# A change to a kernel

A Trainium2 kernel in raw Bass. Each change is traced through the code before it is run; then its result is given, and at the end why.

## The inputs

From the reference program:

~~~python
D_MODEL = 1024
BATCH = 1
SEQ = 512
DEPTH = 1
MLA_HEADS = 8
MLA_NOPE = 64
MLA_ROPE = 32
MLA_V = 64
MLA_Q_LORA = 512
MLA_KV_LORA = 256
DIL_HEADS = 8
DIL_HEAD_DIM = 64
DIL_PATTERNS = ((128, 1), (512, 4), (2048, 16))
DIL_WIDTH = DIL_HEADS * DIL_HEAD_DIM
MIX_WIDTH = MLA_HEADS * MLA_V + DIL_WIDTH
IN_COLS = MLA_Q_LORA + MLA_KV_LORA + MLA_ROPE + 3 * DIL_WIDTH
SPLITS = (MLA_Q_LORA,
          MLA_Q_LORA + MLA_KV_LORA,
          MLA_Q_LORA + MLA_KV_LORA + MLA_ROPE,
          MLA_Q_LORA + MLA_KV_LORA + MLA_ROPE + DIL_WIDTH,
          MLA_Q_LORA + MLA_KV_LORA + MLA_ROPE + 2 * DIL_WIDTH)
D_FF = 2816
CONV_WIDTH = 3
ROPE_THETA = 10000.0
EPS = 1e-6
Q_BLOCK = 128
NEG_INF = -1e30
DEPTH_2 = 2
MIX_WIDTH_2 = D_MODEL
DA_WIDTH = MIX_WIDTH_2 // 2
SC_WIDTH = MIX_WIDTH_2 // 4
LRU_WIDTH = MIX_WIDTH_2 - DA_WIDTH - SC_WIDTH
DA_HEAD_DIM = 64
DA_HEADS = DA_WIDTH // (2 * DA_HEAD_DIM)
NUM_BUCKETS = 32
MAX_DISTANCE = 128
SUBLN_EPS = 1e-5
SC_KERNEL = 3
def setup_inputs(seed=0):
    out = dict(first_inputs(seed))
    for name, value in second_inputs(seed + 1).items():
        if name != "x":
            out[name + "_2"] = value
    return out
def setup_inputs(seed=0):
    import zlib
    import numpy as np
    out = dict(_drawn_inputs(seed))
    spreads = {}
    factors = {'g_mix_norm': 5.883,
     'g_q_lat': 8.0,
     'g_kv_lat': 3.434,
     'g_mla_q_nope': 8.0,
     'g_mla_q_pe': 8.0,
     'g_mla_k_nope': 8.0,
     'g_mla_k_pe': 8.0,
     'g_dil_q': 8.0,
     'g_dil_k': 8.0,
     'b_conv': 4.054,
     'ffn1_norm_2': 4.244,
     'lam_k1_2': 5.199,
     'lam_k2_2': 8.0,
     'subln_gain_2': 20.081,
     'lru_conv_b_2': 113.392,
     'lru_ba_2': 200.0,
     'lru_bx_2': 200.0,
     'ffn2_norm_2': 6.284,
     'final_norm_2': 20.871,
     'lru_wa_2': 28.008,
     'lru_lambda_2': 25.312,
     'lru_conv_w_2': 8.0,
     'lru_wx_2': 8.0}
    for name, (base, spread) in spreads.items():
        noise = np.random.default_rng([zlib.crc32(name.encode()), seed]).standard_normal(out[name].shape)
        drawn = base * np.exp(spread * noise) if base else spread * noise
        out[name] = __import__('jax').numpy.asarray(drawn.astype(out[name].dtype))
    for name, factor in factors.items():
        out[name] = (out[name] * factor).astype(out[name].dtype)
    return out
~~~

## The kernel

This version passes the check below. Parts that the changes do not touch are left out, as marked.

~~~python
from contextlib import ExitStack
import math
import numpy as np
import concourse.bass as bass
from concourse import mybir
from concourse.alu_op_type import AluOpType as ALU
ACT = mybir.ActivationFunctionType
F32 = mybir.dt.float32
F32R = mybir.dt.float32r
I32 = mybir.dt.int32
P = 128
S = 512
D = 1024
DT = D // P
FF = 2816
FT = FF // P
HALF = FT // 2
UB = 16
# ... lines 19 to 21 left out
U_ADA, U_IN1, U_QB, U_KVB, U_O = 24, 10, 2, 1, 4
# ... lines 23 to 45 left out
COL, NCOL = column_plan()
# ... lines 47 to 57 left out
        self.per, self.marks, self.used, self.late = {}, {}, set(), ()
class Program:
# ... lines 60 to 86 left out
    def resolve_at(self, name, top, engine):
        for depth in range(top, -1, -1):
            if name in self.scopes[depth]:
                return self.scopes[depth][name]
            if depth:
                L = self.loops[depth - 1]
# ... lines 93 to 104 left out
    def wait(self, engine, *waits, apart=True):
        if self.dry:
            for w in waits:
                if not isinstance(w, Token):
                    self.resolve(w, engine)
            return
        e, latest = self.eng[engine], {}
        self.sem("spare_" + engine)
        for w in waits:
            for t in ([w] if isinstance(w, Token) else self.resolve(w, engine)):
                v = self.value(t)
                key = (t.sem, not isinstance(v, int), tuple(id(L) for L in t.loops if L.open))
                first = self.value(t) if isinstance(v, int) else self.first_turn(t)
                if key not in latest or latest[key][0] < first:
                    latest[key] = (first, v)
        by_register, waited = False, set()
        for (sem, register, _), (first, v) in sorted(latest.items(), key=lambda kv: kv[0][1]):
            if register:
                if sem in waited:
                    e.sem_inc(self.sem("spare_" + engine), 1)
                waited.add(sem)
                assert first > 0, (engine, sem, first)
                by_register = True
            elif v <= self.known.get((engine, sem), 0):
                continue
            else:
                self.known[engine, sem] = v
            e.wait_ge(self.sem(sem), v)
        if by_register and apart:
            e.sem_inc(self.sem("spare_" + engine), 1)
    def run(self, engine, make, *waits, sem=None, by=1, mark=None, apart=False):
        name = sem or engine
        self.sem(name)
        self.wait(engine, *waits, apart=apart or engine == "pool")
# ... lines 139 to 145 left out
    def mark(self, name, *tokens):
        self.scopes[-1][name] = list(tokens)
    def pe(self, make, *waits, **kw):
        return self.run("pe", make, *waits, **kw)
    def act(self, make, *waits, **kw):
        return self.run("act", make, *waits, **kw)
    def dve(self, make, *waits, **kw):
        return self.run("dve", make, *waits, **kw)
    def pool(self, make, *waits, **kw):
        return self.run("pool", make, *waits, **kw)
# ... lines 156 to 158 left out
    def loop(self, n, body, late=()):
        L, start, dry = Loop(n), dict(self.count), self.dry
        for real in ((False,) if dry else (False, True)):
            self.loops.append(L)
            self.scopes.append({})
            if not real:
                self.dry, L.i = True, 0
                body(0)
                self.dry = dry
                L.per = {k: v - start.get(k, 0) for k, v in self.count.items() if v != start.get(k, 0)}
                L.marks = dict(self.scopes[-1])
                for k in self.count:
                    self.count[k] = start.get(k, 0)
            else:
                self.loops.pop()
                scope = self.scopes.pop()
                L.i = 0
                left = sorted((e, n) for e, n in L.used if n in L.marks and not self.covered(L, n, e))
                L.late = tuple(u for u in late if u in left)
                for engine in sorted({e for e, _ in left}):
                    self.wait(engine, *(n for e, n in left if e == engine and (e, n) not in L.late))
                self.loops.append(L)
                self.scopes.append(scope)
                with self.nc.Fori(0, n) as i:
                    L.i = i
                    body(i)
            scope = self.scopes.pop()
            self.loops.pop()
            if not real and not dry:
                continue
        L.open = False
        for k, v in L.per.items():
            self.count[k] = start.get(k, 0) + n * v
        self.scopes[-1].update(scope)
def build(nc, wstream, x_in, pos_in, cols_in, layer_in, const_in, strip_in, bucket_in, rel_in, lru_in, y_out):
    scratch = nc.dram_tensor("bias_by_distance", (8, 640), F32, kind="Internal").ap()
    strips_dram = nc.dram_tensor("bias_strips", (8, P, S), F32, kind="Internal").ap()
    with ExitStack() as ctx:
# ... lines 197 to 208 left out
        ahi = place("ahi", [P, DT, S], F32R)
        alo = place("alo", [P, DT, S], F32R)
        big = top[0]
        hhi = place("hhi", [P, FT, S], F32R)
        hlo = place("hlo", [P, FT, S], F32R)
        def region(name, tile, shape, dt=F32):
            return place(name, shape, dt, at=big + int(tile * TILE))
# ... lines 216 to 222 left out
        sq = [place(f"sq{s}", [P, S]) for s in range(2)]
        tmp = [place(f"tmp{s}", [P, S]) for s in range(4)]
        rstd = place("rstd", [P, S])
        ps = ctx.enter_context(nc.psum_tensor("ps", [P, 8, S], F32))
        def C(name, w=P):
            return const[:, CONST[name]:CONST[name] + w]
        def col(name, j=0):
            return cols[:, COL[name] + j:COL[name] + j + 1]
# ... lines 231 to 234 left out
        EPS, SUB_EPS, HALF_PI = (small[:, n:n + 1] for n in range(3))
# ... lines 236 to 241 left out
        for e in ("act", "dve", "pe", "sp", "pool"):
            k.wait(e, Token("start", 1, ()), t_small)
# ... lines 244 to 249 left out
        k.sem("hi"), k.sem("use")
# ... lines 251 to 265 left out
        def split():
# ... lines 267 to 270 left out
            k.act(lambda e: e.activation(whi[s][:], raw[r][:], ACT.Copy), loaded,
                  *([count("use", g - 1)] if g >= 2 else []), sem="hi")
            k.dve(lambda e: e.tensor_tensor(wlo[s][:], raw[r][:], whi[s][:].bitcast(F32), ALU.subtract),
                  count("hi", g + 1), sem=f"free{r}")
# ... lines 275 to 279 left out
        def product(blocks, first=(), inputs=None, last_part=True):
            u = k.count["use"]
            s = u % 2
            v = u + ahead[s]
            if k.dry and inputs:
                k.wait("pe", *(inputs.values() if isinstance(inputs, dict) else inputs))
            def make(e):
                ins, seen = None, {blocks[0][-1]}
                for b, out, m, rhi, rlo, start, stop, n in blocks:
                    if inputs and n not in seen:
                        seen.add(n)
                        k.wait("pe", inputs[n])
                    ins = mm3(e, out, s, b, m, rhi, rlo, start, stop)
                return ins
            if inputs:
                first = [*first, inputs[blocks[0][-1]]]
            if last_part:
                k.pe(make, count(f"free{v % 2}", v // 2 + 1), *first, sem="use")
                split()
                return count("use", u + 1)
            return k.pe(make, count(f"free{v % 2}", v // 2 + 1), *first)
        def bank(b, m=P, n=S, lo=0):
            return ps[lo:lo + m, b, 0:n]
        def hilo(dst_hi, dst_lo, src, *waits, shift=None, mark=None):
            if shift is None:
                t1 = k.act(lambda e: e.activation(dst_hi(), src, ACT.Copy), *waits)
                t2 = k.dve(lambda e: e.tensor_tensor(dst_lo(), src, dst_hi().bitcast(F32), ALU.subtract), t1)
            else:
                t1 = k.act(lambda e: e.activation(dst_hi(), src, ACT.Identity, bias=shift), *waits)
                t2 = k.dve(lambda e: e.scalar_tensor_tensor(dst_lo(), src, shift, dst_hi().bitcast(F32),
# ... lines 310 to 313 left out
        def norm(src, n, width, gain, shift=None, dst=0, out=None, ready=(), clear=()):
            for j in range(n):
                t = k.act(lambda e: e.activation(sq[j % 2][:], src(j), ACT.Square), f"sq{j % 2}", *ready)
                k.pe(lambda e: e.matmul(bank(7), C("ones"), sq[j % 2][:], start=(j == 0), stop=(j == n - 1)),
                     t, "bank7", t_const, mark=f"sq{j % 2}")
            t = k.act(lambda e: e.activation(rstd[:], bank(7), ACT.Sqrt, bias=EPS, scale=1.0 / width),
                      f"sq{(n - 1) % 2}", "rstd", mark="bank7")
            t_r = k.dve(lambda e: e.reciprocal(rstd[:], rstd[:]), t)
            tokens = []
            for j in range(n):
                if out is not None:
                    t = k.dve(lambda e: e.scalar_tensor_tensor(out(j), src(j), gain(j), rstd[:], ALU.mult, ALU.mult),
                              t_r, *clear)
                    tokens.append(t)
                    continue
                b = j % 2
                t = k.dve(lambda e: e.scalar_tensor_tensor(tmp[b][:], src(j), gain(j), rstd[:], ALU.mult, ALU.mult),
                          t_r, f"tmp{b}")
                tokens.append(hilo(lambda: ahi[:, dst + j, :], lambda: alo[:, dst + j, :], tmp[b][:], t, *clear,
                                   shift=shift(j) if shift else None, mark=f"tmp{b}"))
            k.mark("rstd", t)
            return tokens
        def unit_of(banks, tokens=None, parts=None):
            parts = parts or (lambda kt: (ahi[:, kt, :], alo[:, kt, :]))
            return product([(kt * 2 + m, bank(banks[m]), P, *parts(kt), kt == 0, kt == DT - 1, kt)
                            for kt in range(DT) for m in range(2)], [f"bank{b}" for b in banks], tokens)
# ... lines 340 to 343 left out
        def wide(tokens, n_units, evac, after_first=None, parts=None):
            def chunk(c, j, tokens=None):
                banks = (2 * (c % 2), 2 * (c % 2) + 1)
                t = unit_of(banks, tokens, parts=parts)
                if tokens and c == 0 and after_first:
                    after_first()
                evac(j, banks, t)
                k.mark(f"a{c}", last("dve"))
            for c in range(2):
                chunk(c, 2 * c, tokens)
            if n_units == 4:
                for c in range(2):
                    chunk(c, 4 + 2 * c)
            elif n_units >= 6:
                k.loop(n_units // 2 - 1, lambda i: [chunk(c, i * 4 + (4 + 2 * c)) for c in range(2)])
            if n_units % 2:
                chunk(0, 2 * n_units - 2)
        def into(dst):
            def evac(j, banks, t):
                k.act(lambda e: e.activation(one(dst, j), bank(banks[0]), ACT.Copy), t, mark=f"bank{banks[0]}")
                k.dve(lambda e: e.tensor_copy(one(dst, j + 1), bank(banks[1])), t, mark=f"bank{banks[1]}")
            return evac
        def into_scaled(dst):
            def evac(j, banks, t):
                for m in range(2):
                    k.dve(lambda e: e.tensor_tensor(one(dst, j + m), bank(banks[m]), rstd[:], ALU.mult), t, "rstd",
                          mark=f"bank{banks[m]}")
            return evac
        def one(dst, j, rows=P, lo=0):
            if isinstance(j, int):
                return dst[lo:lo + rows, j, :]
            return dst[lo:lo + rows, bass.ds(j, 1), :].rearrange("p a n -> p (a n)")
        def clear_sum():
            k.dve(lambda e: e.memset(rstd[:], 0.0), "rstd", last("dve"), mark="sum")
        def residual(scale, gain=None):
            def evac(j, banks, t):
                for m in range(2):
                    tx = k.dve(lambda e: e.scalar_tensor_tensor(one(x, j + m), bank(banks[m]), scale(j + m), one(x, j + m),
                                                                ALU.mult, ALU.add), t, mark=f"bank{banks[m]}")
                    if gain:
                        split_input(j + m, gain, tx)
                    tq = k.act(lambda e: e.activation(sq[m][:], one(x, j + m), ACT.Square), tx, f"sq{m}", apart=True)
                    ts = k.dve(lambda e: e.tensor_tensor(rstd[:], rstd[:], sq[m][:], ALU.add), tq, "sum", mark="sum")
                    k.mark(f"sq{m}", ts)
            return evac
        def split_input(j, gain, t):
            t = k.act(lambda e: e.activation(one(ahi, j), one(x, j), ACT.Copy, scale=gain(j)), t, "ahi_read",
                      apart=True)
# ... lines 392 to 397 left out
        def down(scale, gain):
            clear_sum()
            def body(i):
                for c in range(2):
                    banks = (2 * c, 2 * c + 1)
# ... lines 403 to 408 left out
                    evac = residual(scale, gain)
# ... lines 410 to 414 left out
        def last(engine):
            return Token(engine, k.count[engine], tuple(k.loops))
        def used():
            return count("use", k.count["use"])
        def plain_pair(i, tokens=None, after_first=None):
# ... lines 420 to 423 left out
            for m in range(2):
                t = k.dve(lambda e: e.tensor_tensor(tmp[m][:], bank(m), rstd[:], ALU.mult), tg, f"tmp{m}", "rstd", mark=f"bank{m}")
                ts.append(k.act(lambda e: e.activation(tmp[m][:], tmp[m][:], ACT.Silu), t))
                ts[m] = k.pool(lambda e: e.tensor_tensor(tmp[m][:], tmp[m][:], rstd[:], ALU.mult), ts[m])
            tv = unit_of((2, 3), tokens)
            for m in range(2):
                t = k.dve(lambda e: e.tensor_tensor(tmp[m][:], tmp[m][:], bank(2 + m), ALU.mult), tv, ts[m],
                          mark=f"bank{2 + m}")
                hilo(lambda: one(hhi, i * 2 + m), lambda: one(hlo, i * 2 + m), tmp[m][:], t, mark=f"tmp{m}")
        def conv_pair(i, tokens=None, after_first=None):
            def conv(b, dst, off, t, name):
                j = i * 2 + off
                t = k.act(lambda e: e.activation(dst[:], bank(b), ACT.Identity, bias=dyn(cols, j + COL["b_conv"]),
                                                 scale=dyn(cols, j + COL["w_conv2"])), t, name)
                for d, w in ((1, "w_conv1"), (2, "w_conv0")):
                    t = k.dve(lambda e: e.scalar_tensor_tensor(dst[:, d:], bank(b, n=S - d), dyn(cols, j + COL[w]), dst[:, d:],
                                                               ALU.mult, ALU.add), t)
                k.mark(f"bank{b}", t)
                return t
            tg = unit_of((0, 1), tokens)
            ts = []
            for m in range(2):
                t = conv(m, tmp[m], m, tg, f"tmp{m}")
                ts.append(k.act(lambda e: e.activation(tmp[m][:], tmp[m][:], ACT.Silu), t))
            tv = unit_of((2, 3), tokens)
            for m in range(2):
                t = conv(2 + m, tmp[2 + m], FT + m, tv, f"tmp{2 + m}")
                t = k.dve(lambda e: e.tensor_tensor(tmp[m][:], tmp[m][:], tmp[2 + m][:], ALU.mult), t, ts[m],
                          mark=f"tmp{2 + m}")
                hilo(lambda: one(hhi, i * 2 + m), lambda: one(hlo, i * 2 + m), tmp[m][:], t, mark=f"tmp{m}")
        def feed_forward(pair_of, tokens, scale, gain, after_first=None):
            pair_of(0, tokens, after_first)
            k.loop(HALF - 1, lambda i: pair_of(i + 1))
            k.mark("hidden", last("act"), last("dve"))
            k.mark("ahi_read", used())
# ... lines 459 to 486 stand in the diff
        def scores_steps(q, key, d, lo, strip, scale, E, stat, slot, ready, t_strip=()):
            done = {}
            for i in (3, 2, 0, 1):
                b, off, _ = QAT[i]
                done[i] = k.pe(lambda e: e.matmul(ps[:, b, off:off + P * (i + 1)], q[lo:lo + d, P * i:P * (i + 1)],
                                                  key[lo:lo + d, 0:P * (i + 1)], start=True, stop=True),
                               *ready, f"bank{b}")
            done[2] = done[0]
            for i in (3, 2, 0, 1):
                b, off, at = QAT[i]
                tm = k.dve(lambda e: e.tensor_tensor_reduce(
                    out=E[:, at:at + P * (i + 1)], in0=ps[:, b, off:off + P * (i + 1)],
                    in1=strip[:, S - P * (i + 1):S], scale=scale, scalar=-3e38, op0=ALU.add, op1=ALU.max,
                    accum_out=stat[:, i:i + 1]), done[i], f"E{slot}", *t_strip, mark=f"bank{b}", apart=True)
            t = k.dve(lambda e: e.tensor_scalar(stat[:, 4:8], stat[:, 0:4], -1.0, None, ALU.mult), tm)
            yield
            for i in (3, 2, 0, 1):
                at = QAT[i][2]
                te = k.act(lambda e: e.activation(E[:, at:at + P * (i + 1)], E[:, at:at + P * (i + 1)], ACT.Exp,
                                                  bias=stat[:, 4 + i:5 + i], accum_out=stat[:, 8 + i:9 + i]), t)
            yield k.dve(lambda e: e.reciprocal(stat[:, 12:16], stat[:, 8:12]), te)
        def scores(*args):
            return list(scores_steps(*args))[-1]
        def mix_values(E, t_e, PT, vtok, dv, lo, t_v):
            tp = []
            for b, w, at in ((0, 512, 0), (1, 512, 512), (2, 256, 1024)):
                tb = (3, 4, 3)[b]
                def make(e):
                    for j in range(4):
                        if KAT[j][0] == b:
                            for i in range(j, 4):
                                src = QAT[i][2] + P * j
# ... lines 519 to 534 left out
        def weave(*plans):
            turn, live = 0, list(plans)
            while live:
                for plan in list(live):
                    if plan[0] <= turn and next(plan[1], "end") == "end":
                        live.remove(plan)
                turn += 1
        z1 = region("z1", 0, [P, 19, S])
        qt = region("qt", 19, [P, 8, S])
        kvt = region("kvt", 27, [P, 8, S])
        tables = [region(f"table{n}", 35 + n, [P, S]) for n in range(4)]
# ... lines 546 to 572 left out
        for h in range(8):
            b = 4 + h % 2
            t1 = k.pe(lambda e: e.matmul(bank(b), flip[:], hankel[:, h, :], start=True, stop=True), t, t_flip, f"flip{h % 2}")
# ... lines 576 to 584 left out
        for n, f in enumerate(("freq_dil", "freq_mla")):
            a, m, r, q = (angle[:, j, :] for j in range(4))
            cos, sin = tables[2 * n], tables[2 * n + 1]
# ... lines 588 to 593 left out
            t1 = k.act(lambda e: e.activation(sin[:], a, ACT.Sin), t)
            t = k.act(lambda e: e.activation(r, a, ACT.Abs), t)
            t = k.act(lambda e: e.activation(cos[:], r, ACT.Sin, bias=HALF_PI, scale=-1.0), t, mark="angle")
        t_tab = t
# ... lines 598 to 600 left out
        def ada(j, bank_of):
            rows, turned = bank_of
            for m in range(2):
                r, loaded, v = take()
                if not k.dry:
                    L = k.loops[-1] if k.loops else None
                    ada_at.extend((j if isinstance(j, int) else n, v + n * (L.per["take"] if L else 0), m)
                                  for n in range(L.n if L else 1))
                def make(e):
                    for kt in range(DT):
                        ins = e.matmul(ps[0:1, rows[m], 0:2 * P], small[:, 8 + kt:9 + kt], raw[r][:, 2 * kt:2 * kt + 2, :],
                                       start=(kt == 0), stop=(kt == DT - 1))
                    return ins
                t = k.pe(make, loaded, t_c, f"bank{rows[m]}", sem=f"free{r}")
                t = count(f"free{r}", k.count[f"free{r}"])
                k.dve(lambda e: e.tensor_copy(ada_row[:, m, :], ps[0:1, rows[m], 0:2 * P]), t, "ada_row", mark=f"bank{rows[m]}")
            def make(e):
                for n in range(4):
                    ins = e.matmul(ps[:, turned, n:n + 1], ada_row[0:1, n // 2, P * (n % 2):P * (n % 2) + P], ONE,
                                   start=True, stop=True)
                return ins
            t = k.pe(make, last("dve"), f"bank{turned}", mark="ada_row")
            k.dve(lambda e: e.tensor_tensor(dyn(mod, j * 4, 4), ps[:, turned, 0:4], dyn(cols, j * 4 + COL["b_ada"], 4), ALU.add),
                  t, mark=f"bank{turned}")
        k.loop(ADA_EARLY // 2, lambda i: ada(i, ((0, 1), 2)))
        t_mod = last("dve")
        def scaled_gain(n, g, c):
            t = k.dve(lambda e: e.tensor_scalar(gcol[:, 8 * n:8 * n + 8], mod[:, c:c + 8], 1.0, None, ALU.add), last("dve"))
            return k.dve(lambda e: e.tensor_tensor(gcol[:, 8 * n:8 * n + 8], gcol[:, 8 * n:8 * n + 8],
                                                   cols[:, COL[g]:COL[g] + 8], ALU.mult), t)
        t_g = scaled_gain(0, "g_mix", 8)
        for _ in range(2):
            split()
        tokens = norm(lambda j: x[:, j, :], DT, D, lambda j: gcol[:, j:j + 1], lambda j: mod[:, j:j + 1],
# ... lines 635 to 679 stand in the diff
        vtok = region("vtok", 5, [P, 4, P])
        qs = [region("qs0", 37.5, [P, S]), region("qs1", 38.5, [P, S])]
        ks = [region("ks0", 42, [P, S]), region("ks1", 43, [P, S])]
        stat = [place(f"stat{s}", [P, 16]) for s in range(2)]
        for e in ("act", "dve", "pool", "pe"):
            k.wait(e, *t_prep)
        for s in range(2):
            t_kpe = k.dve(lambda e: e.tensor_copy(ks[s][64:96, :], z1[64:96, 18, :]))
        def attend_heads(heads, strip, scale, i, dst, j_ada):
            st = []
            for s, (q, key, d, lo, t_qk, V, olo) in enumerate(heads):
                t = scores(q, key, d, lo, strip, scale, E[s], stat[s], s, t_qk, (t_strip, t_strip2))
                k.mark(f"QK{s}", last("pe"))
                for b in (3, 2, 0, 1):
                    at = QAT[b][2]
                    t2 = k.dve(lambda e: e.tensor_scalar(E[s][:, at:at + P * (b + 1)], E[s][:, at:at + P * (b + 1)],
                                                         stat[s][:, 12 + b:13 + b], None, ALU.mult), t)
                st.append(t2)
            for s, (q, key, d, lo, t_qk, V, olo) in enumerate(heads):
# ... lines 699 to 703 left out
                hilo(lambda: one(ahi, dst(i), 64, olo), lambda: one(alo, dst(i), 64, olo), o, t_o, mark="bank5")
            ada(i + j_ada, ((6, 7), 6))
        def mla(i):
            heads = []
            for s in range(2):
                t1 = k.pool(lambda e: e.tensor_copy(qs[s][0:96, :], one(qt, i * 2 + s, 96)), f"QK{s}")
                t2 = k.pool(lambda e: e.tensor_copy(ks[s][0:64, :], one(kvt, i * 2 + s, 64)))
                t3 = k.pool(lambda e: e.tensor_copy(sq[s][:], one(kvt, i * 2 + s)), f"V{s}")
# ... lines 712 to 724 left out
        def dil(i):
            t1 = k.pool(lambda e: e.tensor_copy(qs[0][:], one(z1, i + 6)), "QK0", "QK1")
            t2 = k.pool(lambda e: e.tensor_copy(ks[0][:], one(z1, i + 10)))
# ... lines 728 to 738 left out
            heads = [(qs[0], ks[0], 64, 64 * s, (t2,), values, 64 * s) for s in range(2)]
# ... lines 740 to 743 left out
        for e in ("pe", "act", "dve"):
            k.wait(e, last("dve"), last("act"), last("pe"))
# ... lines 746 to 749 left out
        tokens = []
# ... lines 751 to 760 left out
        for _ in range(U_PAD):
# ... lines 762 to 767 left out
        W = [region(f"W{n}", 39.5 + n, [P, S]) for n in range(4)] + [tmp[3]]
        stat4 = [stat, [place(f"stat{s}", [P, 16]) for s in range(2, 4)]]
        bd = place("bd", [P, 4, P])
        def head(h):
# ... lines 772 to 794 left out
            for i in (3, 2, 0, 1):
                at, w = QAT[i][2], P * (i + 1)
                t1 = k.dve(lambda e: e.tensor_scalar(E1[:, at:at + w], E1[:, at:at + w], stat1[:, 12 + i:13 + i],
                                                     None, ALU.mult), t)
            for i in (3, 2, 0, 1):
                at, w = QAT[i][2], P * (i + 1)
                t2 = k.dve(lambda e: e.scalar_tensor_tensor(E0[:, at:at + w], E0[:, at:at + w], stat0[:, 12 + i:13 + i],
# ... lines 802 to 817 left out
        def shifted(dst, src, taps, *waits, bias=None):
            if bias is not None:
                t = k.act(lambda e: e.activation(dst, src, ACT.Identity, bias=bias, scale=taps[0]), *waits)
            else:
                t = k.act(lambda e: e.activation(dst, src, ACT.Copy, scale=taps[0]), *waits)
# ... lines 823 to 826 left out
        def decay():
# ... lines 828 to 832 left out
            t1 = k.act(lambda e: e.activation(sc[2], sc[1], ACT.Ln), t)
# ... lines 834 to 843 left out
        def recurrence(f, t_sp, t_x, t_bd):
            nsp = small[:, 24 + f:25 + f]
            xr, r, g, a, th = (w[:] for w in W)
            t_xr = shifted(xr, z2[:, 12 + f, :], [lcol("lru_w", 2 * n + f) for n in (3, 2, 1, 0)], t_x, "W",
                           bias=lcol("lru_b", f))
# ... lines 849 to 854 left out
            t_a = k.act(lambda e: e.activation(a, r, ACT.Exp, scale=nsp), t_r, t_sp)
            t_t = k.act(lambda e: e.activation(th, r, ACT.Tanh, scale=nsp), t_r)
            t1 = k.pool(lambda e: e.tensor_tensor(g, g, xr, ALU.mult), t_i)
# ... lines 858 to 873 left out
        def gated(f, t_x):
            t = k.act(lambda e: e.activation(tmp[2][:], z2[:, 20 + f, :], ACT.Gelu_apprx_tanh), t_x, "tmp2")
            mixed[6 + f] = k.dve(lambda e: e.tensor_tensor(z2[:, 12 + f, :], tmp[2][:], z2[:, 12 + f, :], ALU.mult), t, rec[f],
                                 mark="tmp2")
        mixed, rec = {}, {}
        MIXED_AT = (0, 1, 2, 3, 14, 15, 12, 13)
        def mixed_parts(n):
            hi, lo = (4 + n, 8 + n) if n < 4 else (2 * n + 8, 2 * n + 9) if n < 6 else (n + 14, n + 16)
            return tuple(hhi[:, t, :] if t < FT else hlo[:, t - FT, :] for t in (hi, lo))
        def split_mixed(n):
            src = z2[:, MIXED_AT[n], :]
            hi, lo = mixed_parts(n)
            mixed[n] = hilo(lambda: hi, lambda: lo, src, mixed[n], *([mixed[4], mixed[5]] if n < 6 else [mixed[6], mixed[7], "E00"]))
        def layer(l):
            t_lc = k.dma("pool", "d_lc", lc[:], lambda: layer_in[bass.ds(l, 1)].rearrange("a p n -> (a p) n"),
                         last("act"), last("dve"), last("pe"))
            t_bd = k.dma("pool", "d_bd", bd[:], lambda: lru_in[bass.ds(l, 1)].rearrange("a p b n -> (a p) b n"))
            k.mark("lc", t_lc)
            feed_forward(plain_pair, down_inputs(), lambda j: 0.5, lambda j: dyn(lc, j + LCOL["mix"]), root)
            for n in range(2):
                t = k.dve(lambda e: e.tensor_tensor(small[0:64, 16 + n:17 + n], lc[0:64, LCOL["lam"] + 2 * n:LCOL["lam"] + 2 * n + 1],
                                                    lc[0:64, LCOL["lam"] + 2 * n + 1:LCOL["lam"] + 2 * n + 2], ALU.mult), t_lc)
            t_l = t
            wide(down_inputs(), 6, into_scaled(z2), root)
            t_q = last("dve")
            t = k.pe(lambda e: e.matmul(ps[:, 5, 0:2], C("ones")[0:64, :], small[0:64, 16:18], start=True, stop=True), t_l, "bank5")
            t = k.act(lambda e: e.activation(small[:, 18:20], ps[:, 5, 0:2], ACT.Exp), t, mark="bank5")
            t = k.dve(lambda e: e.tensor_tensor(small[:, 20:21], small[:, 18:19], small[:, 19:20], ALU.subtract), t)
            t = k.dve(lambda e: e.tensor_tensor(small[:, 20:21], small[:, 20:21], lcol("lam_init"), ALU.add), t)
            t = k.dve(lambda e: e.tensor_scalar(small[:, 21:22], small[:, 20:21], -1.0, None, ALU.mult), t)
# ... lines 904 to 911 stand in the diff
                    for m in range(2):
                        quarter_of(2 * m, (6, 7))
                        yield
                        t = quarter_of(2 * m + 1, (6, 7))
                        ready[2 * u + m] = k.dve(lambda e: e.tensor_tensor(z2[:, 2 * u + m, :], bank(6 + m), rstd[:], ALU.mult),
                                                 t, mark=f"bank{6 + m}")
                        yield
                skip()
                k.mark("ahi_read", used())
            def mixers():
                for f in range(2):
                    yield from recurrence(f, t_sp, ready[12 + f], t_bd)
                    yield
                yield
                for f in range(2):
                    yield from short_conv(f, ready[18 + f])
            def finish():
                for f in range(2):
                    gated(f, ready[20 + f])
# ... lines 931 to 937 stand in the diff
            feed_forward(plain_pair, down_inputs(), lambda j: 0.5, lambda j: dyn(lc, j + LCOL["next"]), root)
        k.loop(LAYERS, layer)
        root()
        for j in range(DT):
            k.dve(lambda e: e.scalar_tensor_tensor(x[:, j, :], x[:, j, :], col("final", j), rstd[:], ALU.mult, ALU.mult),
                  "rstd", last("act"))
        k.dma("sp", "d_out", y_out, x[:], last("dve"))
        nc.sync.wait_ge(k.sem("d_out"), 16)
        for s in range(2):
            nc.sync.wait_ge(k.sem(f"ld{s}"), 16 * (U_ALL // 2))
    return sorted(v for _, v, _ in ada_at)
def blocks_of(w, order):
    out = np.zeros((len(order), P, P), w.dtype)
    for n, b in enumerate(order):
        if b is not None:
            kt, c, width = b
            out[n, :, :width] = w[kt * P:(kt + 1) * P, c:c + width]
    return out
def wide_order(n, first=0):
    return [(kt, first + 256 * u + P * m, P) for u in range(n) for kt in range(DT) for m in range(2)]
def down_order():
    order = []
    for pair in range(4):
        for part in range(3):
            blocks = [(8 * part + kt, 256 * pair + P * m, P) for kt in range(min(8, FT - 8 * part)) for m in range(2)]
            order += blocks + [None] * (UB - len(blocks))
    return order
# ... lines 965 to 977 stand in the diff
            order = [(kt, 256 * j + P * m, P) for kt in range(DT) for m in range(2)]
            parts.append(blocks_of(a, order))
            parts.append(blocks_of(b, [(kt, c + off, w) for kt, c, w in order]))
    pairs(v["w_up"][0], v["w_up"][0], FF)
    parts.append(blocks_of(v["w_down"][0], down_order()))
    parts.append(np.zeros((U_PAD * UB, P, P), np.float32))
    tiles = list(range(12)) + [18, 19] + list(range(12, 18)) + [20, 21]
    in2 = [(kt, P * tiles[2 * u + m], P) for u in range(11) for kt in range(DT) for m in range(2)]
    for l in range(LAYERS):
        for n in (1, 2):
            if n == 2:
                parts.append(blocks_of(v["w_in_2"][l], in2 + [None] * UB))
                parts.append(blocks_of(v["w_out_2"][l], wide_order(4)))
            pairs(v[f"ffn{n}_gate_2"][l], v[f"ffn{n}_up_2"][l], 0)
            parts.append(blocks_of(v[f"ffn{n}_down_2"][l], down_order()))
    parts.append(np.zeros((2 * UB, P, P), np.float32))
    rest = np.concatenate(parts).reshape(-1, UB, P, P)
    ada = blocks_of(v["w_ada"][0], wide_order(U_ADA)).reshape(-1, UB, P, P)
    s = np.empty((U_ALL, UB, P, P), np.float32)
    s[ada_at] = ada
    s[np.setdiff1d(np.arange(U_ALL), ada_at)] = rest
# ... lines 999 to 1008 left out
def constants():
    ident = np.eye(P)
    ones = np.ones((P, P))
    blk64 = np.kron(np.eye(2), np.ones((64, 64)) / 64)
    blkq = np.zeros((P, P))
# ... lines 1014 to 1034 left out
    table = np.zeros((P, 1280 + P), np.float32)
# ... lines 1036 to 1039 left out
def kernel(**inputs):
# ... lines 1041 to 1043 left out
    const, strips, table = constants()
# ... lines 1045 to 1047 left out
    cols = columns_of(COL, NCOL, {
# ... lines 1049 to 1051 left out
        "g_dq": np.tile(v["g_dil_q"][0], 2), "g_dk": np.tile(v["g_dil_k"][0], 2), "g_ffn": v["g_ffn_norm"],
# ... lines 1053 to 1086 left out
    args = [nc.dram_tensor(name, shapes[name], mybir.dt.from_np(a.dtype), kind="ExternalInput").ap() for name, a in arrays.items()]
    args.append(nc.dram_tensor("y_out", (P, DT, S), F32, kind="ExternalOutput").ap())
# ... lines 1089 to 1092 left out
~~~

## The check

Each version is built for the chip and then run in the instruction-level simulator with its race detector on. The run must end, and the outputs must be finite and agree with the reference within bounds. A version can fail by a data race, a semaphore race, a deadlock, NaN or inf, wrong values, a read of memory that it has not written, or a refusal by the build. The simulator fills memory that was never written with NaN and refuses most reads of bytes that still belong to an earlier tile. The race detector takes semaphore waits and drains, with what follows from them, as order. Queue order serves between TensorE's matmuls and transposes, except in the row-tile case below; on another engine it does not order a compute instruction's write after an earlier compute instruction's read, whatever the distance. It also counts as data races, when nothing orders them, two engines on one PSUM bank and 32-partition quadrant, reads included; two matmuls from different row tiles of one tiling mode into one bank and quadrant; and two Pool instructions in which different Q7 cores both read or both write the same 16 partitions, the cores being counted from each operand's start partition. A wait on an engine's compute instruction covers its earlier compute instructions. Most reads of SBUF or PSUM bytes last written under another tensor's name are refused, padding included.

## Change 1, to the kernel above

~~~diff
--- before.py
+++ after.py
@@ -459,28 +459,28 @@
             for e in ("act", "dve"):
                 k.wait(e, "lc")
             down(scale, gain)
-        def head_norm(src, dst, rows, ones_name, gain, t_in, b, s, tables=None):
-            t = k.act(lambda e: e.activation(sq[s][0:rows, :], src(), ACT.Square), f"sq{s}", *t_in)
-            t = k.pe(lambda e: e.matmul(bank(b, rows), C(ones_name)[0:rows, 0:rows], sq[s][0:rows, :], start=True, stop=True),
-                     t, f"bank{b}", mark=f"sq{s}", apart=True)
-            t = k.act(lambda e: e.activation(sq[s][0:rows, :], bank(b, rows), ACT.Sqrt, bias=EPS[0:rows]), t)
-            t = k.dve(lambda e: e.reciprocal(sq[s][0:rows, :], sq[s][0:rows, :]), t)
-            y = tmp[s]
-            if tables is None:
-                t = k.dve(lambda e: e.scalar_tensor_tensor(dst(), src(), gain[0:rows], sq[s][0:rows, :], ALU.mult, ALU.mult), t)
-                k.mark(f"sq{s}", t)
-                k.mark(f"bank{b}", t)
-                return t
-            cos, sin, perm = tables
-            ty = k.dve(lambda e: e.scalar_tensor_tensor(y[0:rows, :], src(), gain[0:rows], sq[s][0:rows, :], ALU.mult, ALU.mult),
-                       t, f"tmp{s}")
-            t = k.pe(lambda e: e.matmul(bank(b, rows), C(perm)[0:rows, 0:rows], y[0:rows, :], start=True, stop=True), ty)
-            t2 = k.dve(lambda e: e.tensor_tensor(sq[s][0:rows, :], bank(b, rows), sin[0:rows, :], ALU.mult), t)
-            t1 = k.pool(lambda e: e.tensor_tensor(y[0:rows, :], y[0:rows, :], cos[0:rows, :], ALU.mult), t)
-            t = k.dve(lambda e: e.tensor_tensor(dst(), y[0:rows, :], sq[s][0:rows, :], ALU.add), t1, t2)
-            for name in (f"sq{s}", f"bank{b}", f"tmp{s}"):
+        def head_norm(tile, rows, ones_name, gain, t_in, s, table):
+            r, y = (w[0:rows, :] for w in slots[s])
+            t = k.act(lambda e: e.activation(r, tile, ACT.Square), f"sq{s}", t_in)
+            yield
+            t = k.pe(lambda e: e.matmul(bank(s, rows), C(ones_name)[0:rows, 0:rows], r, start=True, stop=True), t, f"bank{s}")
+            yield
+            t = k.act(lambda e: e.activation(r, bank(s, rows), ACT.Sqrt, bias=EPS[0:rows]), t)
+            yield
+            t = k.dve(lambda e: e.reciprocal(r, r), t)
+            t = k.dve(lambda e: e.scalar_tensor_tensor(tile if table is None else y, tile, gain, r, ALU.mult, ALU.mult), t)
+            if table is not None:
+                cos, sin, perm = table
+                yield
+                t = k.pe(lambda e: e.matmul(bank(s, rows), C(perm)[0:rows, 0:rows], y, start=True, stop=True), t)
+                yield
+                t2 = k.dve(lambda e: e.tensor_tensor(r, bank(s, rows), sin[0:rows, :], ALU.mult), t)
+                t1 = k.pool(lambda e: e.tensor_tensor(y, y, cos[0:rows, :], ALU.mult), t)
+                yield
+                t = k.dve(lambda e: e.tensor_tensor(tile, y, r, ALU.add), t1, t2)
+            for name in (f"sq{s}", f"bank{s}"):
                 k.mark(name, t)
-            return t
+            yield
         QAT = {3: (0, 0, 0), 2: (1, 0, 512), 0: (1, 384, 896), 1: (2, 0, 1024)}
         KAT = {0: (0, 0, 0), 1: (1, 0, 512), 3: (1, 384, 896), 2: (2, 0, 1024)}
         PACKED = 1280
@@ -635,45 +635,87 @@
                       ready=(t_x,), clear=(t_g,))
         k.wait("act", t_strips, t_g)
         k.wait("dve", t_strips)
-        wide(dict(enumerate(tokens)), U_IN1 - 1, into(z1))
-        t = product([(kt * 2, bank(2, 96), 96, ahi[:, kt, :], alo[:, kt, :], kt == 0, kt == DT - 1, kt)
-                     for kt in range(DT)], ["bank2"])
-        t_z = k.act(lambda e: e.activation(z1[0:96, 18, :], bank(2, 96), ACT.Copy), t, mark="bank2")
-        t_zd = last("dve")
-        tok_q = norm(lambda j: z1[:, j, :], 4, 512, lambda j: col("g_q_lat", j), ready=(t_z, t_zd), clear=(used(),))
-        for u in range(U_QB):
-            banks = range(4)
-            t = product([(kt * 4 + h, bank(h, 96), 96, ahi[:, kt, :], alo[:, kt, :], kt == 0, kt == 3, kt)
-                         for kt in range(4) for h in range(4)], [f"bank{b}" for b in banks], tok_q)
-            for h in range(4):
-                if h % 2:
-                    k.act(lambda e: e.activation(qt[0:96, 4 * u + h, :], bank(h, 96), ACT.Copy), t, mark=f"bank{h}")
+        q_parts = [(hlo[:, 5 + j, :], hlo[:, 9 + j, :]) for j in range(4)]
+        kv_parts = [(hhi[:, j, :], hhi[:, 2 + j, :]) for j in range(2)]
+        rms_q, rms_kv = region("rms_q", 39, [P, S]), region("rms_kv", 42, [P, S])
+        def latent(j, b, t, parts, gain, out, stat_bank):
+            n = len(parts)
+            hi, lo = parts[j]
+            th = k.act(lambda e: e.activation(hi, bank(b), ACT.Copy, scale=col(gain, j)), t)
+            tq = k.act(lambda e: e.activation(sq[j % 2][:], bank(b), ACT.Square), f"sq{j % 2}")
+            tl = k.dve(lambda e: e.scalar_tensor_tensor(lo, bank(b), col(gain, j), hi.bitcast(F32), ALU.mult, ALU.subtract), th)
+            k.mark(f"bank{b}", tq, tl)
+            def add_up():
+                t = k.pe(lambda e: e.matmul(bank(stat_bank), C("ones"), sq[j % 2][:], start=(j == 0), stop=(j == n - 1)),
+                         tq, mark=f"sq{j % 2}")
+                if j == n - 1:
+                    t = k.act(lambda e: e.activation(out[:], bank(stat_bank), ACT.Sqrt, bias=EPS, scale=1.0 / (n * P)), t)
+                    k.mark(f"bank{stat_bank}", k.dve(lambda e: e.reciprocal(out[:], out[:]), t))
+            return add_up, tl
+        t = unit_of((4, 5), dict(enumerate(tokens)))
+        a = [latent(j, 4 + j, t, q_parts, "g_q_lat", rms_q, 3) for j in range(2)]
+        t = unit_of((6, 7))
+        for add_up, _ in a:
+            add_up()
+        a = [latent(2 + j, 6 + j, t, q_parts, "g_q_lat", rms_q, 3) for j in range(2)]
+        t = unit_of((4, 5))
+        for add_up, _ in a:
+            add_up()
+        t_q_lat = a[1][1]
+        kv_lat = [latent(j, 4 + j, t, kv_parts, "g_kv_lat", rms_kv, 2) for j in range(2)]
+        done = {}
+        def tiles(jobs, evac, first=()):
+            for n, (tile, rows, blocks) in enumerate(jobs):
+                b = 4 + tile % 4
+                for c in range(0, len(blocks), 4):
+                    t = product([(blk, bank(b, rows), rows, hi, lo, c + q == 0, c + q == len(blocks) - 1, 0)
+                                 for q, (blk, hi, lo) in enumerate(blocks[c:c + 4])],
+                                [f"bank{b}", *first], last_part=n == len(jobs) - 1 and c + 4 >= len(blocks))
+                    if c + 4 < len(blocks):
+                        yield
+                evac(tile, b, t)
+                yield
+        def products():
+            for u in range(U_QB):
+                yield from tiles([(4 * u + h, 96, [(kt * 4 + h, *q_parts[kt]) for kt in range(4)]) for h in range(4)],
+                                 q_out, (t_q_lat,))
+                if u == 0:
+                    for add_up, _ in kv_lat:
+                        add_up()
+            yield from tiles([(h, P, [(kt * 8 + h, *kv_parts[kt]) for kt in range(2)]) for h in range(8)],
+                             kv_out, (kv_lat[1][1],))
+            inputs = [(ahi[:, kt, :], alo[:, kt, :]) for kt in range(DT)]
+            for first in (6, 8, 10, 12, 18, 14, 16):
+                if first == 18:
+                    yield from tiles([(18, 96, [(kt * 2, *inputs[kt]) for kt in range(DT)])], z_out)
                 else:
-                    k.dve(lambda e: e.tensor_copy(qt[0:96, 4 * u + h, :], bank(h, 96)), t, mark=f"bank{h}")
-        tok_kv = norm(lambda j: z1[:, 4 + j, :], 2, 256, lambda j: col("g_kv_lat", j), dst=4, ready=(t_z, t_zd),
-                      clear=(t_z,))
-        t = product([(kt * 8 + h, bank(h if h < 7 else 7), P, ahi[:, 4 + kt, :], alo[:, 4 + kt, :], kt == 0, kt == 1, kt)
-                     for h in range(8) for kt in range(2)], [f"bank{b}" for b in range(8)], tok_kv)
-        for h in range(8):
-            if h % 2:
-                k.act(lambda e: e.activation(kvt[:, h, :], bank(h), ACT.Copy), t, mark=f"bank{h}")
-            else:
-                k.dve(lambda e: e.tensor_copy(kvt[:, h, :], bank(h)), t, mark=f"bank{h}")
-        t_a, t_d = last("act"), last("dve")
+                    yield from tiles([(first + m, P, [(kt * 2 + m, *inputs[kt]) for kt in range(DT)]) for m in range(2)], z_out)
+        def q_out(h, b, t):
+            done["q", h] = k.dve(lambda e: e.tensor_tensor(qt[0:96, h, :], bank(b, 96), rms_q[0:96, :], ALU.mult), t,
+                                 mark=f"bank{b}")
+        def kv_out(h, b, t):
+            done["kv", h] = k.dve(lambda e: e.tensor_tensor(kvt[:, h, :], bank(b), rms_kv[:], ALU.mult), t, mark=f"bank{b}")
+        def z_out(j, b, t):
+            rows = 96 if j == 18 else P
+            done["z", j] = k.act(lambda e: e.activation(z1[0:rows, j, :], bank(b, rows), ACT.Copy), t, mark=f"bank{b}")
         rot_q = (tables[2], tables[3], "permq")
         rot_d = (tables[0], tables[1], "perm64")
-        head_norm(lambda: z1[0:96, 18, :], lambda: z1[0:96, 18, :], 96, "blkq", col("g_k"), (t_a, t_d, t_tab), 4, 0, rot_q)
-        def prep_mla(i):
-            for s in range(2):
-                head_norm(lambda: one(qt, i * 2 + s, 96), lambda: one(qt, i * 2 + s, 96), 96, "blkq", col("g_q"),
-                          (t_a, t_d, t_tab), 4 + s, s, rot_q)
-                head_norm(lambda: one(kvt, i * 2 + s, 64), lambda: one(kvt, i * 2 + s, 64), 64, "blk64", col("g_k"),
-                          (), 4 + s, s)
-        k.loop(4, prep_mla)
-        def prep_dil(i):
-            for s, (base, g) in enumerate(((6, "g_dq"), (10, "g_dk"))):
-                head_norm(lambda: one(z1, i + base), lambda: one(z1, i + base), P, "blk64", col(g), (), 4 + s, s, rot_d)
-        k.loop(4, prep_dil)
+        slots = [(sq[0], tmp[0]), (sq[1], tmp[1]), (rstd, tmp[2]), (region("slot3", 43, [P, S]), tmp[3])]
+        jobs = [(("q", h), qt[0:96, h, :], 96, "blkq", "g_q", rot_q) for h in range(8)]
+        jobs += [(("kv", h), kvt[0:64, h, :], 64, "blk64", "g_k", None) for h in range(8)]
+        for j in range(4):
+            jobs += [(("z", 6 + j), z1[:, 6 + j, :], P, "blk64", "g_dq", rot_d)]
+        for j in range(4):
+            jobs += [(("z", 10 + j), z1[:, 10 + j, :], P, "blk64", "g_dk", rot_d)]
+        jobs += [(("z", 18), z1[0:96, 18, :], 96, "blkq", "g_k", rot_q)]
+        def head_norms(s):
+            for key, tile, rows, ones_name, gain, table in jobs[s::4]:
+                while key not in done:
+                    yield
+                yield from head_norm(tile, rows, ones_name, col(gain)[0:rows], done[key], s, table)
+        k.mark("sq2", *tokens)
+        k.wait("pool", t_tab)
+        weave((0, products()), *((1 + s, head_norms(s)) for s in range(4)))
         t_prep = (last("dve"), last("act"), last("pe"), last("pool"))
         E = [region(f"E{s}", 2.5 * s, [P, PACKED]) for s in range(2)]
         PT = region("PT", 35, [P, PACKED])
@@ -904,8 +946,6 @@
             k.dve(lambda e: e.tensor_tensor(small[:, 22:23], lcol("subln"), lcol("sub_scale"), ALU.mult))
             t_sp = decay()
             k.mark("decay", t_sp)
-            for e in ("pe", "act", "dve", "pool"):
-                k.wait(e, last("dve"), last("act"), last("pe"), used())
             ready = {}
             def projection():
                 for u in range(6, 11):
@@ -931,7 +971,12 @@
                 for n in (4, 5, 6, 7, 0, 1, 2):
                     yield
                     split_mixed(n)
-            weave((0, projection()), (0, head(0)), (6, head(1)), (12, head(2)), (18, head(3)), (8, mixers()), (22, finish()))
+            rest = projection()
+            for _ in range(4):
+                next(rest)
+            for e in ("pe", "act", "dve", "pool"):
+                k.wait(e, last("dve"), last("act"), t_q)
+            weave((0, rest), (0, head(0)), (4, head(1)), (8, head(2)), (12, head(3)), (6, mixers()), (20, finish()))
             split_mixed(3)
             clear_sum()
             wide(mixed, U_O, residual(lambda j: 1.0, lambda j: lcol("ffn2", j)), parts=mixed_parts)
@@ -965,13 +1010,13 @@
 def stream_of(v, ada_at):
     parts = []
     w = v["w_in"][0]
-    in1 = wide_order(3)
-    in1 += [(kt, 800 + 256 * u + P * m, P) for u in range(6) for kt in range(DT) for m in range(2)]
-    for kt in range(DT):
-        in1 += [(kt, 704, 96), None]
-    parts.append(blocks_of(w, in1))
+    parts.append(blocks_of(w, wide_order(3)))
     parts.append(blocks_of(v["w_q_b"][0], [(kt, 96 * (4 * u + h), 96) for u in range(2) for kt in range(4) for h in range(4)]))
     parts.append(blocks_of(v["w_kv_b"][0], [(kt, P * h, P) for kt in range(2) for h in range(8)]))
+    order = wide_order(4, 800)
+    for kt in range(DT):
+        order += [(kt, 704, 96), None]
+    parts.append(blocks_of(w, order + wide_order(2, 1824)))
     parts.append(blocks_of(v["w_o"][0], wide_order(4)))
     def pairs(a, b, off):
         for j in range(HALF):
~~~

### Trace

1. Hunks in the diff's order.
- `head_norm` becomes a generator. It takes r and y from `slots[s]`, uses PSUM bank s, waits on and marks `sq{s}` and `bank{s}`, and drops the `tmp{s}` wait and mark.
- The w_in section becomes `latent`, `tiles`, `products` and four woven `head_norms(s)`. New names are `q_parts` (hlo), `kv_parts` (hhi), `rms_q`, `rms_kv` and `slot3`. Banks 4 to 7 serve products, 2 and 3 statistics, 0 to 3 head norms.
- In `layer`, the four-engine wait before `projection` goes. Four steps of `projection` run first, then there is a narrower wait, and the weave offsets change.
- `stream_of` puts q_b and kv_b after the first three w_in units, followed by the rest of w_in.

2. Region overlap. hhi and hlo hold 22 tiles each, laid out consecutively from `big`.
- `q_parts` are hlo 5..8 and 9..12, region tiles 27..34, which is all of `kvt` (27..34).
- `kv_parts` are tiles 0..3, inside `z1` columns 0..3, which the new code never writes as z1.
- Does `kv_out` overwrite q parts still in use? It waits on the kv product's PE token. The PE executes matmuls in program order, and both q units are issued earlier, so the q reads are finished. `kvt` is then read under its own name.
- `rms_q` is tile 39, `rms_kv` 42 and `slot3` 43. The tables are 35..38. These do not overlap one another.

3. Stream order against consumption. Units are consumed as three `unit_of` calls (q latent 0..1, 2..3, kv latent), two q units, one kv unit, then columns 6, 8, 10, 12, the 96-wide column 18, then 14 and 16.
- The stream gives `wide_order(3)`, two q_b units, one kv_b unit, `wide_order(4, 800)`, the 704 block, then `wide_order(2, 1824)`. Since 800 + 4·256 = 1824, this matches.
- kv block index `kt * 8 + h` matches the kv_b order, and q index `kt * 4 + h` matches q_b. Closed.

4. Partial products. With `last_part` false, `count["use"]` stays and the same slot s is read. Only the last part of the last tile calls `split()`. Start is `c + q == 0` and stop is the last block, so one bank accumulates across parts. Interleaved head norms write banks 0..3, so no `first_mm` clears bank 4..7 bits mid-group. Closed.

5. Statistics of the q latent. `latent(0)` and `latent(1)` square into sq[0] and sq[1]. After the next `unit_of`, both `add_up` calls matmul them into bank 3 and mark `sq0`, `sq1` with PE tokens. `latent(2)` and `latent(3)` wait on those marks before squaring again, and their `add_up` calls follow the third `unit_of`. The last one produces `rms_q`. Every sq tile is consumed before being rewritten.

6. Statistics of the kv latent. `kv_lat = [latent(j, 4 + j, t, kv_parts, "g_kv_lat", rms_kv, 2) for j in range(2)]` issues its two Squares at once, into sq[0] and sq[1]. Its `add_up` calls are deferred to `if u == 0: for add_up, _ in kv_lat: add_up()` inside `products`, after the four q tiles. The marks `sq0` and `sq1` still name the older PE reads for q latents 2 and 3; `latent` itself marks only `bank{b}`. Does anything write sq[0] in between?

7. The weave by hand. Plans are `(0, products())` and `(1 + s, head_norms(s))`. Each q tile has four blocks, so one product, one evac, one yield.
- Turn 0: q0 product and `q_out`.
- Turn 1: q1; then head_norms(0) finds `("q", 0)` in `done` and issues `activation(r, tile, ACT.Square)` with r = sq[0][0:96]. Its waits are `sq0` (the old PE token) and `done["q", 0]`.
- Turn 2: q2; head 0 issues the matmul reading sq[0] into bank 0; head 1 squares into sq[1].
- Turn 3: q3; head 0 issues `activation(r, bank(0), Sqrt)` into sq[0], waiting on its turn-2 matmul; head 1 issues its matmul; head 2 squares into rstd.
- Turn 4: `products` resumes first and runs the kv `add_up` calls. The j = 0 matmul reads sq[0] and waits only for `tq`, the kv Square.

8. So the kv squares in sq[0] and sq[1] are overwritten on rows 0..95 before the sum over 128 partitions reads them.
- Is the turn-4 PE read of sq[0] ordered against head 0's turn-3 Sqrt write on ACT? The write waits on the turn-2 matmul, which precedes the read, so it gives nothing in that direction.
- The read waits on `tq`, an ACT count earlier than both the turn-1 Square and the Sqrt.
- PE's other waits before it: turn 3's head 1 matmul waits on head 1's Square of turn 2, which ACT issues before the Sqrt. Product q3 waits on bank 7's mark (latent 3), `t_q_lat` and a `free` count, all older.
- No path from the Sqrt to the read exists, and none from the read to the Sqrt. ACT writes while PE reads the same bytes, unordered.

9. sq[1] for comparison. Head 1's Square precedes the turn-3 matmul on PE, hence the j = 1 read. Head 1's Sqrt comes in turn 4 on ACT behind `activation(out[:], bank(stat_bank), Sqrt)`, which waits on the j = 1 matmul. That pair is ordered but holds q head 1's squares instead of the kv latent's. `rms_kv` is therefore wrong in value too, and it scales every `kvt` column.

10. Bank 2. Head 2's first matmul is in turn 4, after `add_up` marks `bank2`, and it waits on that mark. Bank 3's mark comes from the `rms_q` reciprocal. Both close.

11. The dropped `tmp{s}` waits. y is written by DVE after a reciprocal that waits ACT, which waited PE, which waited the Square, which waited a later DVE token. The norm's readers of tmp lie behind that chain, and later jobs chain through `sq{s}`. For slot 2, `k.mark("sq2", *tokens)` covers rstd's norm readers. `sq3` has no earlier mark; how an unknown name resolves is in left-out lines. slot3's earlier contents are also unseen.

12. Operands. All head norm operands start at partition 0, each DVE instruction has at most one PSUM input, and Pool touches only SBUF. In `layer`, the new wait names `last("dve")`, `last("act")` and `t_q` for four engines, dropping last("pe") and `used()`; the `head` body that would settle it is mostly left out.

13. Weighing. The kv statistic's squares are replaced in sq[0] and sq[1] before use, on every schedule, because head 0's and head 1's matmuls, issued on PE ahead of the sums, wait on the Squares that overwrite them. The same place leaves ACT's Sqrt on sq[0] and PE's read of it unordered, which a detector based on waits flags whatever the timing. Wrong values would only be seen at the final comparison, so the race is expected first. The forecast is a data race on sq[0], with wrong values as the runner-up.

Verdict before the run: it fails with a data race (chance of passing: 4 in 100).

### Result

The version failed with a data race.

~~~text
PsumBankConflict: PSUM bank conflict (core 0): DVE READ(ps) and the earlier Activation READ(ps) both use PSUM bank 4, partitions 0-31, and nothing orders them: the earlier instruction is Activation instruction #41 and engine DVE is only synchronized with Activation instructions through #40.
Prior Instruction I-488 : ACT Activation out=[dt.float32@sq0_67_set:[[512, 128], [1, 512]]] in=[dt.float32@ps_set+2048:[[4096, 128], [1, 512]], 0, 1, 0] func=ActivationFunctionType.Square  update:S[s_act]++1
Current Instruction I-490 : DVE TensorScalarPtr wait:S[s_act]>=25 out=[dt.float32r@hlo_59_set+4608:[[11264, 128], [1, 512]]] in=[dt.float32@ps_set+2048:[[4096, 128], [1, 512]], dt.float32@cols_61_set+64:[[276, 128], [1, 1]], dt.float32@hlo_59_set+2560:[[11264, 128], [1, 512]]] op0=AluOpType.mult reverse0=False op1=AluOpType.subtract reverse1=False apply_transpose=False is_tensor_scalar_addr=False is_scalar_tensor_tensor=True is_tensor_tensor_scan=False negate_second_output=False  update:S[s_dve]++1
~~~

## Trying a fix

The message sets ACT's Square (#41) against DVE's subtract, both reading bank 4: offset 2048 is 4·512. DVE's `hlo` offsets, 4608 output and 2560 input, are tiles 9 and 5, so this is `latent` at j = 0. The change issues Copy `th`, Square `tq`, then `tl` waiting only on `th`. Semaphore target 25 thus reaches ACT #40, leaving the Square unordered. Every `latent` call repeats this. Making `tl` wait on `tq` also keeps both reads apart. Separately, steps 6 to 8 hold: turn 1 overwrites the kv squares before turn 4 sums them. Summing in `q_out` at h = 0 precedes `head_norms(0)` and keeps the sums behind the first q product.

~~~diff
--- before.py
+++ after.py
@@ -644,5 +644,5 @@
             th = k.act(lambda e: e.activation(hi, bank(b), ACT.Copy, scale=col(gain, j)), t)
             tq = k.act(lambda e: e.activation(sq[j % 2][:], bank(b), ACT.Square), f"sq{j % 2}")
-            tl = k.dve(lambda e: e.scalar_tensor_tensor(lo, bank(b), col(gain, j), hi.bitcast(F32), ALU.mult, ALU.subtract), th)
+            tl = k.dve(lambda e: e.scalar_tensor_tensor(lo, bank(b), col(gain, j), hi.bitcast(F32), ALU.mult, ALU.subtract), th, tq)
             k.mark(f"bank{b}", tq, tl)
             def add_up():
@@ -680,7 +680,4 @@
                 yield from tiles([(4 * u + h, 96, [(kt * 4 + h, *q_parts[kt]) for kt in range(4)]) for h in range(4)],
                                  q_out, (t_q_lat,))
-                if u == 0:
-                    for add_up, _ in kv_lat:
-                        add_up()
             yield from tiles([(h, P, [(kt * 8 + h, *kv_parts[kt]) for kt in range(2)]) for h in range(8)],
                              kv_out, (kv_lat[1][1],))
@@ -692,4 +689,7 @@
                     yield from tiles([(first + m, P, [(kt * 2 + m, *inputs[kt]) for kt in range(DT)]) for m in range(2)], z_out)
         def q_out(h, b, t):
+            if h == 0:
+                for add_up, _ in kv_lat:
+                    add_up()
             done["q", h] = k.dve(lambda e: e.tensor_tensor(qt[0:96, h, :], bank(b, 96), rms_q[0:96, :], ALU.mult), t,
                                  mark=f"bank{b}")
~~~

Waiting on `tq` covers Copy and Square, so DVE reads each latent bank after ACT. The kv sums in turn 0 mark `sq0` and `sq1` with their PE reads before head norms write there, and mark `bank2` before head 2 uses it. No wait turns back on itself. The remaining risk is a hidden fault in `layer`, whose wait narrowed and whose head offsets shrank while most `head` lines are left out; a pass is somewhat likelier than not. Chance of passing: 66 in 100.

The patched version passed the check.

The run passed, so the bank order holds in the simulator; the patched version was not run on a chip. The patch cures the fault and keeps the change. Moving the kv sums was never run alone, so that hunk is not proven separately. It gives up some deferral: the sums follow one q tile rather than four, and the first scaling in `q_out` is issued behind the `rms_kv` reciprocal.

## Why change 1 failed

The rule stands in the check and on the Trainium skill's PSUM page: two engines that read one bank and quadrant must be ordered, although neither writes. A wait on an ACT compute instruction covers that instruction and the earlier compute ones, so waiting on the Copy leaves the later Square free. Before the change, `into` read each bank with one engine, and the latents' `norm` worked from `z1` in SBUF.

A run on a chip could go wrong: that page measures ScalarE reads against VectorE reads on one bank and quadrant raising `PSUM_COLLISION`, with wrong data for colliding readers. Whether the two overlap in a given run depends on timing.

The trace in hindsight. The forecast of a data race was right in kind but rested on another fault: step 13 expected the first race on `sq[0]`, while the reported one comes earlier, in `latent`. Steps 5 and 6 examined `latent` only for its sq tiles and never asked which engines read its bank. Step 12 counts PSUM inputs per DVE instruction, which says nothing about a second engine.

The fault of steps 6 to 9 is supported by the printed weave, and the patched version mends it by summing before the first head norm. No run showed its failure by itself. Steps 11 and 12 left `sq3` and the layer wait to unseen lines; the pass of the patched version reports no fault there.

To carry over. When two engines access one PSUM bank and 32-partition quadrant, check that waits, direct or through other instructions, order every access of the one against every access of the other, in either direction, since two reads conflict as well.
